# Fourier output weights: the even/odd row sums of the first two chunks move from GpSimd to VectorE, with the ScalarE and VectorE order adjusted

A Trainium2 kernel in raw Bass, reviewed for correctness before it was run.

## The reference

~~~python
import math
import jax, jax.numpy as jnp
from jax import lax
import numpy as np
D_MODEL = 1024
BATCH = 1
SEQ = 512
DEPTH = 1
CHUNK = 64
Q_BLOCK = 128
PLE_DIM = 256
D_MIX = D_MODEL
D_ATTN = D_MIX // 2
D_CONV = D_MIX - D_ATTN
N_HEADS_A = 4
HEAD_DIM_V = D_ATTN // N_HEADS_A
HEAD_DIM_QK = HEAD_DIM_V // 2
CONV_WIDTH = 3
N_IN_PARTS = 8
D_IN = 4 * D_ATTN + 4 * D_CONV
EPS = 1e-6
SUBLN_EPS = 1e-5
def rms_norm(x, gain, eps=EPS):
    xf = x.astype(jnp.float32)
    y = xf * lax.rsqrt(jnp.mean(xf * xf, axis=-1, keepdims=True) + eps)
    return (y * gain.astype(jnp.float32)).astype(x.dtype)
def alibi_slopes(n_heads):
    return jnp.exp2(-8.0 * jnp.arange(1, n_heads + 1, dtype=jnp.float32) / n_heads)
def diff_attention(q, k, v, lam, slopes):
    seq = q.shape[1]
    scale = HEAD_DIM_QK ** -0.5
    outs = []
    for q0 in range(0, seq, Q_BLOCK):
        k_end = q0 + Q_BLOCK
        t = jnp.arange(q0, k_end)
        s = jnp.arange(k_end)
        scores = jnp.einsum('bqhmd,bkhmd->bhmqk', q[:, q0:k_end], k[:, :k_end]).astype(jnp.float32) * scale
        dist = jnp.abs(t[:, None] - s[None, :]).astype(jnp.float32)
        allowed = (s[None, :] // CHUNK) <= (t[:, None] // CHUNK)
        bias = jnp.where(allowed[None], -slopes[:, None, None] * dist[None], -jnp.inf)
        probs = jax.nn.softmax(scores + bias[None, :, None], axis=-1)
        weights = probs[:, :, 0] - lam * probs[:, :, 1]
        outs.append(jnp.einsum('bhqk,bkhd->bqhd', weights.astype(v.dtype), v[:, :k_end]))
    return jnp.concatenate(outs, axis=1)
def first_inputs(seed: int = 0) -> dict:
    key = jax.random.key(seed)
    ks = jax.random.split(key, 16)
    f32 = jnp.float32
    x = jax.random.normal(ks[0], (BATCH, SEQ, D_MODEL), f32)
    p = jax.random.normal(ks[1], (DEPTH, BATCH, SEQ, PLE_DIM), f32)
    pre_norm_gain = 1.0 + 0.02 * jax.random.normal(ks[2], (DEPTH, D_MODEL), f32)
    w_in = jax.random.normal(ks[3], (DEPTH, D_MODEL, D_IN), f32) * D_MODEL ** -0.5
    lambda_q1 = 0.1 * jax.random.normal(ks[4], (DEPTH, HEAD_DIM_QK), f32)
    lambda_k1 = 0.1 * jax.random.normal(ks[5], (DEPTH, HEAD_DIM_QK), f32)
    lambda_q2 = 0.1 * jax.random.normal(ks[6], (DEPTH, HEAD_DIM_QK), f32)
    lambda_k2 = 0.1 * jax.random.normal(ks[7], (DEPTH, HEAD_DIM_QK), f32)
    subln_gain = 1.0 + 0.02 * jax.random.normal(ks[8], (DEPTH, HEAD_DIM_V), f32)
    conv_w = jax.random.normal(ks[9], (DEPTH, CONV_WIDTH, D_CONV), f32) * CONV_WIDTH ** -0.5
    w_out = jax.random.normal(ks[10], (DEPTH, D_MIX, D_MODEL), f32) * D_MIX ** -0.5
    post_norm_gain = 1.0 + 0.02 * jax.random.normal(ks[11], (DEPTH, D_MODEL), f32)
    w_ple_proj = jax.random.normal(ks[12], (DEPTH, PLE_DIM, D_MODEL), f32) * PLE_DIM ** -0.5
    ple_norm_gain = 1.0 + 0.02 * jax.random.normal(ks[13], (DEPTH, D_MODEL), f32)
    w_ple_gate = jax.random.normal(ks[14], (DEPTH, D_MODEL, D_MODEL), f32) * D_MODEL ** -0.5
    return {"x": x, "p": p, "pre_norm_gain": pre_norm_gain, "w_in": w_in,
            "lambda_q1": lambda_q1, "lambda_k1": lambda_k1, "lambda_q2": lambda_q2,
            "lambda_k2": lambda_k2, "subln_gain": subln_gain, "conv_w": conv_w,
            "w_out": w_out, "post_norm_gain": post_norm_gain, "w_ple_proj": w_ple_proj,
            "ple_norm_gain": ple_norm_gain, "w_ple_gate": w_ple_gate}
def first_block(x, p, pre_norm_gain, w_in, lambda_q1, lambda_k1, lambda_q2, lambda_k2,
              subln_gain, conv_w, w_out, post_norm_gain, w_ple_proj, ple_norm_gain, w_ple_gate):
    bsz, seq, _ = x.shape
    slopes = alibi_slopes(N_HEADS_A)
    for i in range(DEPTH):
        lambda_init = 0.8 - 0.6 * math.exp(-0.3 * i)
        h = rms_norm(x, pre_norm_gain[i])
        proj = h @ w_in[i]
        q, k, v, z_a, b_gate, c_gate, u, z_c = jnp.split(proj, N_IN_PARTS, axis=-1)
        q = q.reshape(bsz, seq, N_HEADS_A, 2, HEAD_DIM_QK)
        k = k.reshape(bsz, seq, N_HEADS_A, 2, HEAD_DIM_QK)
        v = v.reshape(bsz, seq, N_HEADS_A, HEAD_DIM_V)
        lam = (jnp.exp(jnp.sum((lambda_q1[i] * lambda_k1[i]).astype(jnp.float32)))
               - jnp.exp(jnp.sum((lambda_q2[i] * lambda_k2[i]).astype(jnp.float32)))
               + lambda_init)
        attn = diff_attention(q, k, v, lam, slopes)
        attn = rms_norm(attn, subln_gain[i], SUBLN_EPS) * (1.0 - lambda_init)
        attn = attn.reshape(bsz, seq, D_ATTN) * jax.nn.silu(z_a)
        g = c_gate * u
        g_pad = jnp.pad(g, ((0, 0), (CONV_WIDTH - 1, 0), (0, 0)))
        conv = conv_w[i, 0] * g_pad[:, 0:seq]
        for j in range(1, CONV_WIDTH):
            conv = conv + conv_w[i, j] * g_pad[:, j:j + seq]
        conv_out = b_gate * conv * jax.nn.silu(z_c)
        mixed = jnp.concatenate([attn, conv_out], axis=-1) @ w_out[i]
        x = x + rms_norm(mixed, post_norm_gain[i])
        e = rms_norm(p[i] @ w_ple_proj[i], ple_norm_gain[i])
        x = x + jax.nn.sigmoid(x @ w_ple_gate[i]) * e
    return x
DEPTH_2 = 2
N_MIXERS = 2
FOURIER_GROUPS = 4
FOURIER_GROUP_DIM = D_MODEL // FOURIER_GROUPS
RET_HEADS = 4
RET_QK_DIM = D_MODEL // RET_HEADS
RET_V_DIM = 2 * RET_QK_DIM
RET_CHUNK = 128
ROPE_BASE = 10000.0
D_FF = -(-8 * D_MODEL // (3 * 256)) * 256
def rmsnorm(x, g):
    xf = x.astype(jnp.float32)
    y = xf * lax.rsqrt(jnp.mean(xf * xf, axis=-1, keepdims=True) + EPS)
    return (y * g.astype(jnp.float32)).astype(x.dtype)
def modulate(h, shift, scale):
    return h * (1.0 + scale[:, None, :]) + shift[:, None, :]
def fourier_mixer(h, w_o):
    B, S, D = h.shape
    hg = h.astype(jnp.float32).reshape(B, S, FOURIER_GROUPS, FOURIER_GROUP_DIM)
    f = jnp.fft.fftn(hg, axes=(1, 3), norm="ortho").real.astype(h.dtype)
    return f.reshape(B, S, D) @ w_o
def rotary(x, pos):
    half = x.shape[-1] // 2
    inv_freq = ROPE_BASE ** (-jnp.arange(half, dtype=jnp.float32) / half)
    ang = pos[:, None] * inv_freq[None, :]
    cos, sin = jnp.cos(ang), jnp.sin(ang)
    x1, x2 = x[..., :half], x[..., half:]
    return jnp.concatenate([x1 * cos - x2 * sin, x1 * sin + x2 * cos], axis=-1)
def chunk_retention(q, k, v, log_gamma, inclusive):
    B, H, S, dk = q.shape
    dv = v.shape[-1]
    C = RET_CHUNK
    N = S // C
    to_chunks = lambda a: jnp.moveaxis(a.reshape(B, H, N, C, a.shape[-1]), 2, 0)
    qc, kc, vc = to_chunks(q), to_chunks(k), to_chunks(v)
    t = jnp.arange(C)
    diff = t[:, None] - t[None, :]
    mask = (diff >= 0) if inclusive else (diff > 0)
    lg = log_gamma.astype(jnp.float32)[:, None, None]
    dmask = jnp.where(mask, jnp.exp(jnp.where(mask, diff, 0).astype(jnp.float32) * lg), 0.0)
    tf = t.astype(jnp.float32)[None, :, None]
    q_decay = jnp.exp((tf + 1.0) * lg)
    k_decay = jnp.exp((C - 1.0 - tf) * lg)
    chunk_decay = jnp.exp(C * lg)
    def step(R, xs):
        qb, kb, vb = xs
        scores = jnp.einsum('bhtd,bhsd->bhts', qb, kb) * dmask
        inner = jnp.einsum('bhts,bhsv->bhtv', scores, vb)
        cross = jnp.einsum('bhtd,bhdv->bhtv', qb, R) * q_decay
        R = R * chunk_decay + jnp.einsum('bhsd,bhsv->bhdv', kb * k_decay, vb)
        return R, inner + cross
    R0 = jnp.zeros((B, H, dk, dv), jnp.float32)
    _, out = lax.scan(step, R0, (qc, kc, vc))
    return jnp.moveaxis(out, 0, 2).reshape(B, H, S, dv)
def retention_mixer(h, w_in, w_out, log_g_fwd, log_g_bwd):
    B, S, _ = h.shape
    H, dk, dv = RET_HEADS, RET_QK_DIM, RET_V_DIM
    proj = h @ w_in
    q, k, v, g = jnp.split(proj, [H * dk, 2 * H * dk, 2 * H * dk + H * dv], axis=-1)
    heads = lambda a, d: a.astype(jnp.float32).reshape(B, S, H, d).transpose(0, 2, 1, 3)
    pos = jnp.arange(S, dtype=jnp.float32)
    q = rotary(heads(q, dk), pos)
    k = rotary(heads(k, dk), pos) * (dk ** -0.5)
    v = heads(v, dv)
    y_fwd = chunk_retention(q, k, v, log_g_fwd, True)
    flip = lambda a: jnp.flip(a, axis=2)
    y_bwd = flip(chunk_retention(flip(q), flip(k), flip(v), log_g_bwd, False))
    y = y_fwd + y_bwd
    mu = jnp.mean(y, axis=-1, keepdims=True)
    var = jnp.mean(jnp.square(y - mu), axis=-1, keepdims=True)
    y = (y - mu) * lax.rsqrt(var + EPS)
    y = y.transpose(0, 2, 1, 3).reshape(B, S, H * dv).astype(h.dtype)
    return (jax.nn.silu(g) * y) @ w_out
def swiglu(h, w_in, w_out):
    gate, up = jnp.split(h @ w_in, 2, axis=-1)
    return (jax.nn.silu(gate) * up) @ w_out
def second_inputs(seed: int = 0) -> dict:
    key = jax.random.key(seed)
    ks = jax.random.split(key, 14)
    D, F = D_MODEL, D_FF
    n_four = len(range(0, DEPTH_2, N_MIXERS))
    n_ret = len(range(1, DEPTH_2, N_MIXERS))
    ret_in_w = 2 * RET_HEADS * RET_QK_DIM + 2 * RET_HEADS * RET_V_DIM
    ret_v_w = RET_HEADS * RET_V_DIM
    nrm = lambda k, shape, s: jax.random.normal(k, shape, jnp.float32) * s
    return {
        "x": nrm(ks[0], (BATCH, SEQ, D), 1.0),
        "c": nrm(ks[1], (BATCH, D), 1.0),
        "w_ada": nrm(ks[2], (DEPTH_2, D, 6 * D), 0.5 * D ** -0.5),
        "b_ada": nrm(ks[3], (DEPTH_2, 6 * D), 0.01),
        "norm_mix_g": 1.0 + nrm(ks[4], (DEPTH_2, D), 0.02),
        "norm_ffn_g": 1.0 + nrm(ks[5], (DEPTH_2, D), 0.02),
        "w_fourier_out": nrm(ks[6], (n_four, D, D), D ** -0.5),
        "w_ret_in": nrm(ks[7], (n_ret, D, ret_in_w), D ** -0.5),
        "w_ret_out": nrm(ks[8], (n_ret, ret_v_w, D), ret_v_w ** -0.5),
        "w_ffn_in": nrm(ks[9], (DEPTH_2, D, 2 * F), D ** -0.5),
        "w_ffn_out": nrm(ks[10], (DEPTH_2, F, D), F ** -0.5),
        "final_norm_g": 1.0 + nrm(ks[11], (D,), 0.02),
        "w_ada_final": nrm(ks[12], (D, 2 * D), 0.5 * D ** -0.5),
        "b_ada_final": nrm(ks[13], (2 * D,), 0.01),
    }
def second_block(x, c, w_ada, b_ada, norm_mix_g, norm_ffn_g, w_fourier_out, w_ret_in, w_ret_out,
              w_ffn_in, w_ffn_out, final_norm_g, w_ada_final, b_ada_final):
    hidx = jnp.arange(RET_HEADS, dtype=jnp.float32)
    log_g_fwd = jnp.log1p(-jnp.exp2(-5.0 - hidx))
    log_g_bwd = jnp.flip(log_g_fwd)
    c_act = jax.nn.silu(c)
    for i in range(DEPTH_2):
        mod = c_act @ w_ada[i] + b_ada[i]
        sh1, sc1, g1, sh2, sc2, g2 = jnp.split(mod, 6, axis=-1)
        h = modulate(rmsnorm(x, norm_mix_g[i]), sh1, sc1)
        j = i // N_MIXERS
        if i % N_MIXERS == 0:
            m = fourier_mixer(h, w_fourier_out[j])
        else:
            m = retention_mixer(h, w_ret_in[j], w_ret_out[j], log_g_fwd, log_g_bwd)
        x = x + g1[:, None, :] * m
        h = modulate(rmsnorm(x, norm_ffn_g[i]), sh2, sc2)
        x = x + g2[:, None, :] * swiglu(h, w_ffn_in[i], w_ffn_out[i])
    shf, scf = jnp.split(c_act @ w_ada_final + b_ada_final, 2, axis=-1)
    return modulate(rmsnorm(x, final_norm_g), shf, scf)
def setup_inputs(seed=0):
    out = dict(first_inputs(seed))
    for name, value in second_inputs(seed + 1).items():
        if name != "x":
            out[name + "_2"] = value
    return out
def reference(
    x, p, pre_norm_gain, w_in, lambda_q1, lambda_k1, lambda_q2, lambda_k2, subln_gain, conv_w,
    w_out, post_norm_gain, w_ple_proj, ple_norm_gain, w_ple_gate, c_2, w_ada_2, b_ada_2,
    norm_mix_g_2, norm_ffn_g_2, w_fourier_out_2, w_ret_in_2, w_ret_out_2, w_ffn_in_2,
    w_ffn_out_2, final_norm_g_2, w_ada_final_2, b_ada_final_2,
):
    x = first_block(
        x, p, pre_norm_gain, w_in, lambda_q1, lambda_k1, lambda_q2, lambda_k2, subln_gain,
        conv_w, w_out, post_norm_gain, w_ple_proj, ple_norm_gain, w_ple_gate,
    )
    return second_block(
        x, c_2, w_ada_2, b_ada_2, norm_mix_g_2, norm_ffn_g_2, w_fourier_out_2, w_ret_in_2,
        w_ret_out_2, w_ffn_in_2, w_ffn_out_2, final_norm_g_2, w_ada_final_2, b_ada_final_2,
    )
_drawn_inputs = setup_inputs
def setup_inputs(seed=0):
    import zlib
    import numpy as np
    out = dict(_drawn_inputs(seed))
    spreads = {}
    factors = {'lambda_k1': 4.164,
     'lambda_q2': 4.39,
     'subln_gain': 6.354,
     'post_norm_gain': 4.275,
     'ple_norm_gain': 7.597,
     'b_ada_2': 5.312,
     'norm_mix_g_2': 44.333,
     'norm_ffn_g_2': 8.0,
     'final_norm_g_2': 8.049,
     'b_ada_final_2': 4.289}
    for name, (base, spread) in spreads.items():
        noise = np.random.default_rng([zlib.crc32(name.encode()), seed]).standard_normal(out[name].shape)
        drawn = base * np.exp(spread * noise) if base else spread * noise
        out[name] = __import__('jax').numpy.asarray(drawn.astype(out[name].dtype))
    for name, factor in factors.items():
        out[name] = (out[name] * factor).astype(out[name].dtype)
    return out
~~~

## The kernel before

This version passed the check below.

Parts that the change does not touch are left out, as marked.

~~~python
import concourse.bass as bass
from concourse import mybir
from contextlib import ExitStack
P = 128
S = 512
D = 1024
KD = D // P
NH = 4
FF = 2816
FT = FF // P
NF = S // 2 + 2
HALF = (12, FT - 12)
TB = S // P
RING = 4
QUARTERS = 4
QW = 1024 // QUARTERS
LAM_INIT = 0.2
HT = S // 2
KH = 4
WARM = 10
SPLIT = {4: (6, 7), 5: (7,), 6: (4, 5, 6, 7), 7: (6, 7)}
SPLIT_AT = {4: 0, 5: 2, 6: 3, 7: 7}
MIDDLE = {4: 4, 5: 4, 6: 6, 7: 6}
N_ADA = 14
ADA_RING = 2
ADA_LAG = 6
COL = {}
NCOL = 0
# ... lines 29 to 42 left out
ATT_KS = (0, 1, 2, 4, 5, 6, 7, 3)
CH = {}
_c = 0
for _name, _n in (("body", 8 * NH), ("out", 8), ("ple", 2), ("gate", 8), ("dft1", 1), ("dft2", 2), ("fout", 8),
                  ("up0a", 24), ("down0a", 12), ("up0b", 20), ("down0b", 10),
                  ("ret", 12), ("retbody", 16 * (NH - 1)), ("retout", 4),
# ... lines 49 to 51 left out
N_LOAD = _c
N_CHUNK = N_LOAD + 2
TI = {}
_c = 0
for _name, _n in (("body", 8 * NH), ("out", 8), ("ple", 8), ("gate", 8), ("dft1", 8), ("dft2", 8), ("fout", 8),
                  ("up0a", 24), ("down0a", 8), ("up0b", 20), ("down0b", 8),
                  ("ret", 20), ("retbody", 28 * (NH - 1)), ("retout", 8),
# ... lines 59 to 61 left out
BANK, TURN = [], []
_turns = [0] * 7
for _t in range(_c):
    BANK.append(_t % RING)
for _t in range(TI["out"], TI["up0a"]):
    BANK[_t] = (0, 1, 2, 5, 6, 3, 4)[(_t - TI["out"]) % 7]
for _name, _order in (("fout", (4, 3, 0, 1, 2, 5, 6, 4)), ("down0a", (4, 5, 0, 1, 2, 3, 4, 5)), ("down0b", (4, 5, 0, 1, 2, 3, 4, 5)),
                      ("down1a", (4, 5, 0, 1, 2, 3, 4, 5)), ("down1b", (4, 5, 0, 1, 2, 3, 4, 5))):
    for _m, _b in enumerate(_order):
# ... lines 71 to 77 left out
AUX = {}
# ... lines 79 to 97 left out
def build(nc, W, ADA, XT, PT, COLS, DIST, ROPE, DECAY, OUT):
    fp32, f32r = mybir.dt.float32, mybir.dt.float32r
    ALU, ACT, AX = mybir.AluOpType, mybir.ActivationFunctionType, mybir.AxisListType
    ctx = ExitStack()
    with ctx:
        def sb(name, shape, dt=fp32):
            return ctx.enter_context(nc.sbuf_tensor(name, shape, dt))
        def sem(name):
            return ctx.enter_context(nc.semaphore(name))
        w_raw = sb("w_raw", [P, RING, 1024])
        w_hi = sb("w_hi", [P, RING, 1024], f32r)
        w_lo = sb("w_lo", [P, RING, 1024], f32r)
        ada_raw = sb("ada_raw", [P, ADA_RING, 1024])
        ada_acc = sb("ada_acc", [P, 1024])
        X = sb("X", [P, KD, S])
# ... lines 113 to 131 left out
        banks = ctx.enter_context(nc.psum_tensor("banks", [P, 8, 512], fp32))
# ... lines 133 to 153 left out
        SC = area(6, 4).rearrange("p (u m) s -> p u m s", m=2)
        WT = area(10, 2)
        CG = area(12)
        G = scr[:, 13 * S:14 * S + 2]
        lamt = scr[:, 15 * S:15 * S + 256]
        MIX, E = area(0, 8), area(8, 8)
        PV = scr[:, 16 * S:18 * S]
        XH, XL = b_hi, b_lo
        MID = S // 2 + 1
# ... lines 163 to 168 left out
        KQ = ada_raw[:, :, :].rearrange("p a (b s) -> p (a b) s", s=S)
        T2 = area(0, 2)
        SG = area(2, 2)
        HD = area(4, 2)
# ... lines 173 to 176 left out
        FM = area(0, 4)
        EDGE_W = area(4, 2).rearrange("p k s -> p (k s)")
        EVEN = S // 2 + 2
        edge_hi, edge_lo = (b[:, 10, 0:EVEN] for b in (b_hi, b_lo))
        def edge_rows(buf, m):
            return buf[:, 1 + 2 * (m // 4), m % 4 * P:(m % 4 + 1) * P]
        def fout_blocks(n, odd):
            slot = w_raw[:, (CH["fout"] + n) % RING, :]
            if n < 3:
                return slot[:, odd * S:(odd + 1) * S]
            return slot.rearrange("p (b two j) -> p b two j", two=2, j=P)[:, :, odd, :]
        GG, Y = area(0, 4), area(4, 4)
        COS, SIN = area(8), area(9)
        DEC = scr[:, 10 * S:10 * S + 896]
        RT = area(12, 4)
        VR = area(16, 2)
        raw_in = [sem(f"raw_in{s}") for s in range(RING)]
        whi = sem("whi")
        wlo = sem("wlo")
        w_used = sem("w_used")
        ada_in = [sem(f"ada_in{s}") for s in range(ADA_RING)]
        ada_sum, ada_folded = sem("ada_sum"), sem("ada_folded")
        ada_moved, ada_made = sem("ada_moved"), sem("ada_made")
        x_in = [sem(f"x_in{m}") for m in range(KD)]
        first_in, first_hi, rest_in, start_hi = sem("first_in"), sem("first_hi"), sem("rest_in"), sem("start_hi")
        cols_in, p_in, dist_in, rope_in, dec_in = (
            sem(n) for n in ("cols_in", "p_in", "dist_in", "rope_in", "dec_in"))
        const = sem("const")
        link_s = sem("dve_link")
        tile_ready, raw_ready, z_ready = sem("tile_ready"), sem("raw_ready"), sem("z_ready")
        pre_sum = sem("pre_sum")
        bank_read = [sem(f"bank_read{b}") for b in range(7)]
        aux_ready, aux_free = sem("aux_ready"), sem("aux_free")
        sq_ready, sq_added, r_ready = sem("sq_ready"), sem("sq_added"), sem("r_ready")
        res_done = sem("res_done")
        h_ready, h_hi, a_ready = sem("h_ready"), sem("h_hi"), sem("a_ready")
        lam_in, lam_e = sem("lam_in"), sem("lam_e")
        qk_scaled, qk_high = sem("qk_scaled"), sem("qk_high")
        za_t, sc_ready, sc_read, nm_ready, ex_ready, w_ready = (
            sem(n) for n in ("za_t", "sc_ready", "sc_read", "nm_ready", "ex_ready", "w_ready"))
        o_sum_hi, o_sum_lo = sem("o_sum_hi"), sem("o_sum_lo")
        v_hi, wt_hi, pv_ready, o_copied, o_sq, o_r, o_out, mix_hi, mix_ready = (
            sem(n) for n in ("v_hi", "wt_hi", "pv_ready", "o_copied", "o_sq", "o_r", "o_out", "mix_hi",
                             "mix_ready"))
        zc_t, cv_out = sem("zc_t"), sem("cv_out")
        y_sum, y_rest, sum_hi, sum_lo = (sem(n) for n in ("y_sum", "y_rest", "sum_hi", "sum_lo"))
        p_hi, p_ready = sem("p_hi"), sem("p_ready")
        x_new, xg_hi, xg_ready, e_ready = (sem(n) for n in ("x_new", "xg_hi", "xg_ready", "e_ready"))
        gt_s, xh, xl, shift_hi, shift_ready = (
            sem(n) for n in ("gt_s", "xh", "xl", "shift_hi", "shift_ready"))
        z_hi, sine_hi, cos_fixed, cos_hi, edge_fixed, edge_hi_made, edge_shift = (
            sem(n) for n in ("z_hi", "sine_hi", "cos_fixed", "cos_hi", "edge_fixed", "edge_hi_made", "edge_shift"))
        edge_zero, edge_in, edge_w_hi, edge_w, w_sum, even_sum = (
            sem(n) for n in ("edge_zero", "edge_in", "edge_w_hi", "edge_w", "w_sum", "even_sum"))
        half_ready, half_read, half_sq, half_sum, half_stats, half_ln, half_r = (
            sem(n) for n in ("half_ready", "half_read", "half_sq", "half_sum", "half_stats", "half_ln", "half_r"))
        half_h, half_hi, half_a, half_scaled, half_done, fin = (
            sem(n) for n in ("half_h", "half_hi", "half_a", "half_scaled", "half_done", "fin"))
        hid_t, hid_hi, hid_ready = (sem(n) for n in ("hid_t", "hid_hi", "hid_ready"))
        signs, mid_ready, z_mirrored, z_sum, sine_done = (
            sem(n) for n in ("signs", "mid_ready", "z_mirrored", "z_sum", "sine_done"))
        x_scaled, x_done = sem("x_scaled"), sem("x_done")
        rot, rot_hi, rot_ready, v_mean, vv_hi, v_ready, gg_t, pd, pd_hi, y_sq, y_qs, y_r, y_f, y_hi, y_ready = (
            sem(n) for n in ("rot", "rot_hi", "rot_ready", "v_mean", "vv_hi", "v_ready", "gg_t", "pd", "pd_hi",
                             "y_sq", "y_qs", "y_r", "y_f", "y_hi", "y_ready"))
        out_done, e_ln, post_ln = sem("out_done"), sem("e_ln"), sem("post_ln")
        block = ctx.enter_context(nc.Block())
        def key_rows(buf):
            return buf[:, 9:12, :].rearrange("p k s -> p (k s)")
        def query_block(buf, b):
            rows = key_rows(buf).rearrange("p (s q) -> p s q", q=3 * P)
            return rows[:, 0:b + 1, b * P:(b + 1) * P] if b < 3 else rows[:, 1:4, 0:P]
        def key_row(s):
            return slice(7 * P, 8 * P) if s == 3 else slice(S * s, S * s + S - P * s)
        def score_at(b):
            return slice(P, 3 * P) if b == 1 else slice(0, (b + 1) * P)
        NORMS = dict(pre=0, post=1, ple=2, four=3, ffn0=4, rnorm=5, ffn1=6, final=7)
        def col(name, n=0, k=1):
            return cols[:, COL[name] + n:COL[name] + n + k]
        def added(v):
            return (0, 6, 13)[v]
        FRONT, BACK = slice(0, HT), slice(HT, S)
        front_tile = {4: TI["fout"] + 1, 6: TI["retout"], 7: TI["down1b"] + 2}
        def front_of(v, m):
            n = SPLIT[v].index(m)
            return banks[:, BANK[front_tile[v] + n] if v in front_tile else 6, FRONT]
        def back_of(t):
            return banks[:, BANK[t], BACK]
        def embedding_square(m):
            return banks[:, BANK[TI["ple"] + 6 + m % 2], :] if m else sqsum[:, :]
# ... lines 267 to 278 left out
        def _(sp):
            def load_w(at, c, first=False):
                if not first:
                    sp.wait_ge(wlo, at.pieces(c - RING + 1))
                r = c + min(max(c - CH["dft2"], 0), 2)
                src = W[r] if at.i is None else W[bass.ds(at("chunk", r), 1), :, :].rearrange("a p n -> (a p) n")
                sp.dma_start(w_raw[:, c % RING, :], src).then_inc(raw_in[c % RING], 16)
            def load_ada(at, a, first=False):
                if not first:
# ... lines 288 to 291 left out
            def load(at, k):
                load_w(at, pos[0], at.i is None and pos[0] < RING)
                pos[0] += 1
                for _ in range(k):
# ... lines 296 to 313 left out
            sp.dma_start(w_raw[:, 0, 0:HT * 2], W[0][:, 0:HT * 2]).then_inc(first_in, 16)
            sp.dma_start(w_raw[:, 0, HT * 2:], W[0][:, HT * 2:]).then_inc(raw_in[0], 16)
            pos[0] = 1
            load_x(1, 2)
# ... lines 318 to 331 left out
            straight(0, 0)
            sp.wait_ge(edge_zero, 1)
            r0, step = CH["fout"] + 2, P // NH
            for g in range(NH - 1):
                sp.dma_start(EDGE_W[step * g:step * g + 1, 0:S], W[r0 + g][0:1, S:2 * S]).then_inc(edge_in, 16)
            pairs = W[r0 + NH - 1][0:1, :].rearrange("o (m two j) -> o m two j", two=2, j=P)
            sp.dma_start(EDGE_W[step * (NH - 1):step * (NH - 1) + 1, 0:S].rearrange("o (m j) -> o m j", j=P),
                         pairs[:, :, 1, :]).then_inc(edge_in, 16)
            for m in range(NH, KD):
                pairs = W[r0 + m][0:1, :].rearrange("o (g two j) -> o g two j", two=2, j=P)
                for g in range(NH):
                    sp.dma_start(EDGE_W[step * g:step * g + 1, m * P:(m + 1) * P],
                                 pairs[:, g, 1, :]).then_inc(edge_in, 16)
            until(CH["up0a"] + 10)
            turns(7 * KD // 4, 4, 1)
# ... lines 347 to 350 left out
            for done, count, part, first, last in ((half_done, 2, FRONT, 0, 2), (half_done, 4, FRONT, 2, 4),
                                                   (half_done, 6, FRONT, 4, 6), (fin, 2, FRONT, 6, 8),
                                                   (x_done, 2, BACK, 0, 2),
                                                   (x_done, 4, BACK, 2, 4), (fin, 4, BACK, 5, 7),
                                                   (fin, 5, BACK, 7, 8)):
                sp.wait_ge(done, count)
                sp.dma_start(OUT[:, first:last, part], X[:, first:last, part]).then_inc(out_done, 16)
            sp.wait_ge(out_done, 9 * 16)
        @block.gpsimd
        def _(pool):
            def lo_part(at, c, first=False):
                pool.wait_ge(whi, at("chunk", c + 1))
                for q in range(QUARTERS):
                    part = slice(q * QW, (q + 1) * QW)
                    pool.tensor_tensor(w_lo[:, c % RING, part], w_raw[:, c % RING, part],
                                       w_hi[:, c % RING, part].bitcast(fp32), ALU.subtract).then_inc(wlo, 1)
            for c in range(2):
                for q in range(QUARTERS):
                    if q % 2 == 0:
                        pool.wait_ge(*((whi, c + 1) if q else (first_hi if c else start_hi, 1)))
                    part = slice(q * QW, (q + 1) * QW)
                    pool.tensor_tensor(w_lo[:, c, part], w_raw[:, c, part], w_hi[:, c, part].bitcast(fp32),
                                       ALU.subtract).then_inc(wlo, 1)
            for c in range(2, 4):
                lo_part(flat, c)
            def lo_parts(first, last):
                n = (last - first) // 4
                with pool.Fori(0, n) as i:
                    at = At(i, chunk=4)
                    for s in range(4):
                        lo_part(at, first + s)
                for c in range(first + 4 * n, last):
                    lo_part(flat, c)
            lo_parts(4, CH["fout"])
            pool.wait_ge(xl, KD)
            pool.memset(EDGE_W, 0.0).then_inc(edge_zero, 1)
            for n in range(2):
                c = CH["fout"] + n
                even, odd = fout_blocks(n, 0), fout_blocks(n, 1)
                pool.wait_ge(raw_in[c % RING], 16 * (c // RING + 1))
                pool.memset(odd[0:1, :], 0.0).then_inc(even_sum, 1)
                pool.wait_ge(even_sum, 3 * n + 1)
                pool.tensor_tensor(even, even, odd, ALU.add).then_inc(even_sum, 1)
                pool.wait_ge(even_sum, 3 * n + 2)
                pool.tensor_tensor(odd, odd, odd, ALU.add).then_inc(even_sum, 1)
                pool.wait_ge(even_sum, 3 * n + 3)
                pool.tensor_tensor(odd, odd, even, ALU.subtract).then_inc(w_sum, 1)
            lo_parts(CH["fout"], N_LOAD)
        @block.scalar
        def _(act):
            act.dma_start(cols[:, early_cols], COLS[:, early_cols]).then_inc(cols_in, 16)
            def split_w(at, c, first=False, free=False):
                if c >= N_LOAD:
                    return
                if at.i is None and 0 <= c - CH["fout"] < KD:
                    act.wait_ge(w_sum, c - CH["fout"] + 1)
                else:
                    act.wait_ge(raw_in[c % RING], at("slot", 16 * (c // RING + 1)))
                if not first and not free:
                    act.wait_ge(w_used, at("chunk", c - RING + 1))
                act.activation(w_hi[:, c % RING, :], w_raw[:, c % RING, :], ACT.Copy).then_inc(whi, 1)
            def square(at, v, m, src):
                if m >= 3:
                    act.wait_ge(sq_added, added(v) + m - 2)
                dst = sqsum[:, :] if m == 0 else sq[:, m % 2, :]
                act.activation(dst, src, ACT.Square).then_inc(sq_ready, 1)
            def rsqrt(u, n, eps, done, at=flat):
                act.preload_act_table_set("natural_log_exp_and_others")
                act.wait_ge(aux_ready, at("aux", u + 1))
                act.activation(rinv[:, :], aux, ACT.Ln, bias=eps, scale=1.0 / n).then_inc(aux_free, 1)
                act.wait_ge(aux_free, at("aux", u + 1))
                act.activation(rinv[:, :], rinv[:, :], ACT.Exp, scale=-0.5).then_inc(done, 1)
            def vector(g):
                return lambda m: mod[:, KD * g + m:KD * g + m + 1]
            def ada_move(g, at=flat):
                _, part, quads = turned_home(g)
                quads = quads.rearrange("p (f b) -> p f b", b=4)
                act.wait_ge(ada_folded, at("vector", g + 2))
                for b in range(4):
                    for q in range(4):
                        ins = act.activation(quads[32 * q:32 * q + 32, :, b], part[32 * b:32 * b + 32, q:32:4], ACT.Copy)
                ins.then_inc(ada_moved, 1)
            def split_squares(v):
# ... lines 434 to 488 left out
            def halves(c):
                if c:
                    act.activation(w_hi[:, c, 0:HT * 2], w_raw[:, c, 0:HT * 2], ACT.Copy).then_inc(first_hi, 1)
                act.wait_ge(raw_in[c], 16)
                act.activation(w_hi[:, c, HT * 2:], w_raw[:, c, HT * 2:], ACT.Copy).then_inc(whi, 1)
            for m in range(KD):
# ... lines 495 to 499 left out
                if m == 2:
                    act.wait_ge(raw_in[1], 16)
                    halves(1)
                if m == 5:
# ... lines 504 to 657 left out
                    act.wait_ge(e_ln, 1)
                    act.activation(aux, rinv[:, :], ACT.Exp, scale=-0.5).then_inc(r_ready, 1)
                if n == 3:
                    for m in range(4):
                        gate_tile(m)
                        if m == 0:
                            split_w(flat, c0 + n + 4)
                    for m in range(3):
                        gate_post(m)
                if n > 3:
                    gate_tile(n)
                    gate_post(n - 1)
            gate_post(KD - 1)
            act.preload_act_table_set("natural_log_exp_and_others")
            act.wait_ge(aux_ready, AUX["four"] + 1)
            act.activation(rcol[:, :], aux[:, 0:TB], ACT.Ln, bias=eps6, scale=1.0 / D).then_inc(aux_free, 1)
            act.wait_ge(aux_free, AUX["four"] + 1)
            act.activation(rcol[:, :], rcol[:, :], ACT.Exp, scale=-0.5).then_inc(r_ready, 1)
            act.wait_ge(r_ready, NORMS["four"] + 1)
            c0, t1 = CH["dft1"], TI["dft1"]
            def mirrored(g):
                wait_tile(act, flat, t1 + 2 * g + 1)
                src, dst = banks[:, BANK[t1 + 2 * g + 1], :], FM[:, g % 2, :]
                act.activation(dst[:, 2 * P:S], src[:, 2 * P:S], ACT.Identity, bias=zero, scale=rcol[:, 3:4])
                if g == 0:
                    act.wait_ge(mid_ready, 1)
                act.activation(dst[:, 0:2 * P], src[:, 0:2 * P], ACT.Identity, bias=zero, scale=r_mid)
                act.activation(half_hi_row[0:1, 2 * P * g:2 * P * g + P + 1], src[0:1, 0:P + 1], ACT.Identity,
                               bias=zero[0:1], scale=rcol[0:1, 2:3]).then_inc(z_mirrored, 1)
            def sums_hi(g):
                act.wait_ge(z_sum, g + 1)
                act.activation(a_hi[:, 2 * g, :], banks[:, BANK[t1 + 2 * g], :], ACT.Copy).then_inc(z_hi, 1)
            mirrored(0)
            for g in range(1, NH):
                mirrored(g)
                sums_hi(g - 1)
            split_w(flat, c0 + 3)
            sums_hi(NH - 1)
            c0, t0 = CH["dft2"], TI["dft2"]
            def sine_high(g):
                act.wait_ge(sine_done, g + 1)
                act.activation(b_hi[:, 2 * g + 1, 0:2 * P], banks[:, BANK[t0 + 2 * g], 0:2 * P], ACT.Identity,
                               scale=but0, bias=zero).then_inc(sine_hi, 1)
            def cosine_high(g):
                act.wait_ge(cos_fixed, g + 1)
                act.activation(b_hi[:, 2 * g, 0:EVEN], banks[:, BANK[t0 + 2 * g + 1], 0:EVEN],
                               ACT.Copy).then_inc(cos_hi, 1)
            sine_high(0)
            act.wait_ge(aux_free, AUX["fshift"] + 1)
            for g in range(NH):
                step = P // NH
                ins = act.activation(shift_edge[step * g:step * g + 1, :], corr[0:1, NH + g:NH + g + 1], ACT.Copy)
            ins.then_inc(edge_shift, 1)
            cosine_high(0)
            sine_high(1)
            split_w(flat, c0 + 3, free=True)
            cosine_high(1)
            sine_high(2)
            cosine_high(2)
            sine_high(3)
            act.wait_ge(edge_fixed, 1)
            step = P // NH * (NH - 1) + 1
            act.activation(edge_hi[0:step, :], aux[0:step, 0:EVEN], ACT.Copy).then_inc(edge_hi_made, 1)
            split_w(flat, c0 + 4)
            cosine_high(3)
            act.wait_ge(edge_in, 16 * (NH + NH * NH))
            act.activation(a_hi[:, 1, :], EDGE_W[:, 0:S], ACT.Copy)
            act.activation(a_hi[:, 3, :], EDGE_W[:, S:2 * S], ACT.Copy).then_inc(edge_w_hi, 1)
            split_w(flat, c0 + 5)
            c0, t0 = CH["fout"], TI["fout"]
            act.preload_act_table_set("natural_log_exp_and_others")
            split_w(flat, c0 + 4)
            split_w(flat, c0 + 5)
            ada_move(4)
# ... lines 732 to 793 left out
            def down_last(K, m):
                order = gemm_order(K, KD)
                return max(n for n, (k, mm) in enumerate(order) if mm == m) // 8
            swiglu(0, 5, TI["fout"])
            act.dma_start(scr[:, 8 * S:10 * S], ROPE).then_inc(rope_in, 16)
            split_norm(5, 2, AUX["rnorm"], TI["down0b"], vector(6), CH["ret"])
# ... lines 800 to 855 left out
            RB = dict(chunk=16, slot=64, tile=28, bank=4, aux=1, four=4, three=3, one=1)
# ... lines 857 to 892 left out
        def _(dve):
# ... lines 894 to 930 left out
                    return
                dve.wait_ge(sq_ready, 8 * v + m + 1)
                if m >= 2:
                    dve.wait_ge(sq_added, added(v) + m - 1)
                dve.tensor_tensor(sqsum[:, :], sqsum[:, :], sq[:, m % 2, :], ALU.add).then_inc(sq_added, 1)
            def add_sums(m, tokens, sums, gate):
                x = X[:, m, tokens]
                return dve.scalar_tensor_tensor(out=x, in0=banks[:, BANK[TI["fout"] + m], sums], scalar=gate[:, m:m + 1],
                                                in1=x, op0=ALU.mult, op1=ALU.add)
            g_plus, g_minus = mod[:, 2 * KD:3 * KD], gs[:, 0:KD]
            half = S // 2
            def fourier_front(m):
                wait_tile(dve, flat, TI["fout"] + m)
                link(add_sums(m, FRONT, slice(0, half), g_plus))
                return add_sums(m, slice(1, half), slice(half + 1, S), g_plus)
            def fourier_back(m):
                link(add_sums(m, BACK, slice(half, 0, -1), g_plus))
                return add_sums(m, slice(half + 1, S), slice(S - 1, half, -1), g_minus)
            def fourier_tile(m):
                t = TI["fout"] + m
                wait_tile(dve, flat, t)
                for ins in (add_sums(m, FRONT, slice(0, half), g_plus), add_sums(m, BACK, slice(half, 0, -1), g_plus)):
                    ins.then_inc(link_s, 1)
                dve.wait_ge(link_s, linked[0] + 1)
                add_sums(m, slice(1, half), slice(half + 1, S), g_plus)
                linked[0] += 2
                dve.wait_ge(link_s, linked[0])
                ins = add_sums(m, slice(half + 1, S), slice(S - 1, half, -1), g_minus)
                if m:
                    ins.then_inc(res_done, 1)
                else:
                    read_out(ins, t)
            def row_sums(n):
                c = CH["fout"] + n
                even, odd = fout_blocks(n, 0), fout_blocks(n, 1)
                dve.wait_ge(raw_in[c % RING], 16 * (c // RING + 1))
                dve.wait_ge(w_sum, n)
                link(dve.scalar_tensor_tensor(out=even, in0=odd, scalar=but0, in1=even, op0=ALU.mult, op1=ALU.add))
                dve.scalar_tensor_tensor(out=odd, in0=odd, scalar=twice_but0, in1=even, op0=ALU.mult,
                                         op1=ALU.subtract).then_inc(w_sum, 1)
            def front_tile_made(v, m, g):
                if v == 4:
                    fourier_front(m).then_inc(half_read, 1)
                    return
                dve.wait_ge(half_ready, SPLIT_AT[v] + SPLIT[v].index(m) + 1)
                dve.scalar_tensor_tensor(out=X[:, m, FRONT], in0=front_of(v, m),
                                         scalar=mod[:, KD * g + m:KD * g + m + 1], in1=X[:, m, FRONT],
                                         op0=ALU.mult, op1=ALU.add).then_inc(half_read, 1)
            def back_tile_made(v, t0, m, g):
                if v == 4:
                    fourier_back(m).then_inc(res_done, 1)
                    return
                wait_tile(dve, flat, t0 + m)
                dve.scalar_tensor_tensor(out=X[:, m, BACK], in0=back_of(t0 + m),
                                         scalar=mod[:, KD * g + m:KD * g + m + 1], in1=X[:, m, BACK],
                                         op0=ALU.mult, op1=ALU.add).then_inc(res_done, 1)
            def add_full(v, t0, m):
                dve.wait_ge(sq_ready, 8 * v + m + 1)
                wait_read(dve, flat, t0 + m - 1)
                read_out(dve.tensor_tensor(sqsum[:, :], sqsum[:, :], banks[:, BANK[t0 + m], :], ALU.add), t0 + m)
            def add_front(v, t0, m):
                n = SPLIT_AT[v] + SPLIT[v].index(m) + 1
                dve.wait_ge(half_sq, n)
                if m == SPLIT[v][0]:
                    wait_read(dve, flat, t0 + m - 1)
                else:
                    dve.wait_ge(half_sum, n - 1)
                dve.tensor_tensor(sqsum[:, FRONT], sqsum[:, FRONT], front_of(v, m), ALU.add).then_inc(half_sum, 1)
            def add_back(v, t0, m):
                dve.wait_ge(sq_ready, 8 * v + m + 1)
                wait_read(dve, flat, t0 + m - 1)
                read_out(dve.tensor_tensor(sqsum[:, BACK], sqsum[:, BACK], back_of(t0 + m), ALU.add), t0 + m)
            def front_end(v, t0, g):
# ... lines 1004 to 1362 left out
                                                  op0=ALU.mult, op1=ALU.subtract), td + 2 * g + 1)
            def sums_lo(g):
                dve.wait_ge(z_hi, g + 1)
                read_out(dve.tensor_tensor(a_lo[:, 2 * g, :], banks[:, BANK[td + 2 * g], :],
                                           a_hi[:, 2 * g, :].bitcast(fp32), ALU.subtract), td + 2 * g)
            token_pairs(0)
            for g in range(1, NH):
                token_pairs(g)
                sums_lo(g - 1)
            dve.wait_ge(aux_ready, AUX["fshift"] + 1)
            first, edge = (aux[:, 2 * NH * n:2 * NH * (n + 1)].rearrange("p (g n) -> p g n", n=2) for n in range(2))
            link(dve.tensor_reduce(corr[:, 0:NH], first, AX.X, ALU.add))
            link(dve.tensor_copy(corr[:, NH:2 * NH], corr[:, 0:NH]))
            dve.tensor_reduce(corr[0:1, NH:2 * NH], edge[0:1], AX.X, ALU.add).then_inc(aux_free, 1)
            sums_lo(NH - 1)
            dve.wait_ge(aux_free, AUX["fshift"] + 1)
            t0 = TI["dft2"]
            def sine_low(g):
                t = t0 + 2 * g
                dve.wait_ge(sine_hi, g + 1)
                read_out(dve.scalar_tensor_tensor(out=b_lo[:, 2 * g + 1, 0:2 * P], in0=banks[:, BANK[t], 0:2 * P],
                                                  scalar=but0, in1=b_hi[:, 2 * g + 1, 0:2 * P].bitcast(fp32),
                                                  op0=ALU.mult, op1=ALU.subtract), t)
            def cosine_fix(g):
                t = t0 + 2 * g + 1
                wait_tile(dve, flat, t)
                sums = banks[:, BANK[t], :]
                dve.memset(sums[:, EVEN - 1:EVEN], 0.0)
                dve.tensor_tensor(sums[:, 0:1], sums[:, 0:1], corr[:, g:g + 1], ALU.add).then_inc(cos_fixed, 1)
            def cosine_low(g):
                t = t0 + 2 * g + 1
                dve.wait_ge(cos_hi, g + 1)
                read_out(dve.tensor_tensor(b_lo[:, 2 * g, 0:EVEN], banks[:, BANK[t], 0:EVEN],
                                           b_hi[:, 2 * g, 0:EVEN].bitcast(fp32), ALU.subtract), t)
            link(dve.tensor_scalar(g_minus, g_plus, -1.0, None, ALU.mult))
            rows = slice(0, P // NH * (NH - 1) + 1)
            row_sums(2)
            sine_low(0)
            cosine_fix(0)
            sine_low(1)
            cosine_low(0)
            cosine_fix(1)
            sine_low(2)
            cosine_low(1)
            cosine_fix(2)
            sine_low(3)
            cosine_low(2)
            row_sums(3)
            dve.wait_ge(aux_ready, AUX["edge"] + 1)
            dve.wait_ge(edge_shift, 1)
            dve.memset(aux[rows, EVEN - 1:EVEN], 0.0)
            dve.tensor_tensor(aux[rows, 0:1], aux[rows, 0:1], shift_edge[rows, :], ALU.add).then_inc(edge_fixed, 1)
            cosine_fix(3)
            dve.wait_ge(edge_hi_made, 1)
            dve.tensor_tensor(edge_lo[rows, :], aux[rows, 0:EVEN], edge_hi[rows, :].bitcast(fp32),
                              ALU.subtract).then_inc(aux_free, 1)
            cosine_low(3)
            dve.wait_ge(edge_w_hi, 1)
            for n in range(2):
                ins = dve.tensor_tensor(a_lo[:, 1 + 2 * n, :], EDGE_W[:, n * S:(n + 1) * S],
                                        a_hi[:, 1 + 2 * n, :].bitcast(fp32), ALU.subtract)
            ins.then_inc(edge_w, 1)
            t0 = TI["fout"]
            row_sums(4)
            row_sums(5)
            ada_fold(4)
            fourier_tile(0)
            fourier_tile(1)
            row_sums(6)
            ada_collect(4)
            dve.wait_ge(ada_made, 6)
            scale_columns(2, col("ffn", 0, KD), 4)
            fourier_tile(2)
            add_full(4, t0, 1)
            row_sums(7)
            fourier_tile(3)
            add_full(4, t0, 2)
            fourier_tile(4)
            add_full(4, t0, 3)
            fourier_tile(5)
            add_full(4, t0, 4)
            front_end(4, t0, 2)
            def up_body(at, t, j, steps_of_ada=0):
                for n in range(2):
                    dve.wait_ge(hid_t, at("hid", j + n + 1))
                    g, u = t + 2 * n, t + 2 * n + 1
                    read_out(dve.scalar_tensor_tensor(out=SG[:, n, :], in0=T2[:, n, :], scalar=1.0,
                                                      in1=banks[:, BANK[g], :], op0=ALU.add, op1=ALU.mult), g)
                    wait_tile(dve, at, t + 2 * n + 1)
                    wait_read(dve, at, t + 2 * n)
                    read_out(dve.tensor_tensor(HD[:, n, :], SG[:, n, :], banks[:, BANK[u], :], ALU.mult), u)
                    dve.wait_ge(hid_hi, at("hid", j + n + 1))
                    k = j % FT % HALF[0] + n
                    if at.i is None:
# ... lines 1457 to 1627 left out
            PER = dict(tile=28, bank=4, aux=1, four=4, three=3, one=1, sixteen=16)
# ... lines 1629 to 1676 left out
        def _(pe):
            pos = [0, 0]
            def chunk_begins(at, width, fine=False, waits=True):
                c, q = pos
                slot = c % RING
                begins = q == 0
                if not waits:
# ... lines 1684 to 1950 left out
            t0, c0 = TI["dft1"], CH["dft1"]
            slot = c0 % RING
            def rinv_columns():
                wait_read(pe, flat, TI["gate"] + KD - 1)
# ... lines 1955 to 2000 left out
            def table(h, cos):
# ... lines 2002 to 2005 left out
                w = slice(h * S, h * S + NF)
                return w_hi[:, c % RING, w], w_lo[:, c % RING, w]
            def token_sums(out, z_hi, z_lo, h, cos, used, last):
                wh, wl = table(h, cos)
# ... lines 2010 to 2050 left out
            def fourier_out(t0, ts):
                seen, opened = set(), set()
                for k, m in gemm_order(KD, KD):
# ... lines 2054 to 2072 left out
                    if k == KD - 1:
                        if m == 0:
                            pe.wait_ge(aux_free, AUX["edge"] + 1)
                            pe.wait_ge(edge_w, 1)
                        hi, lo = (edge_rows(a, m) for a in (a_hi, a_lo))
                        out = bank[:, 0:EVEN]
# ... lines 2079 to 2091 left out
            cosine_sums(NH - 1)
            pos[0] = CH["fout"]
            fourier_out(TI["fout"], TI["dft2"])
            def swiglu(layer, a_in, with_ada, v, t_in):
                for part, n_hid in zip("ab", HALF):
# ... lines 2097 to 2121 left out
                    gemm(flat, base_t, KD, range(n_hid), rhs_b, lambda k: pe.wait_ge(hid_ready, j + k + 1),
                         split=None if first else v)
            swiglu(0, 1, True, 5, TI["fout"])
            def token_major(at, t0):
                for k in range(KD):
# ... lines 2127 to 2177 left out
            PER = dict(chunk=16, tile=28, bank=4, aux=1, four=4, three=3, one=1)
# ... lines 2179 to 2255 left out
def kernel(**inputs):
# ... lines 2257 to 2281 left out
    data = dict(W=stream, ADA=np.ascontiguousarray(ada), XT=tokens(a["x"][0]), PT=tokens(a["p"][0, 0]),
                COLS=np.ascontiguousarray(cols), DIST=dist, ROPE=rope, DECAY=decay)
    nc = bacc.Bacc("TRN2", target_bir_lowering=False, num_devices=1)
    aps = {k: nc.dram_tensor(f"in_{k}", v.shape, mybir.dt.float32, kind="ExternalInput").ap() for k, v in data.items()}
    out = nc.dram_tensor("out", (P, KD, S), mybir.dt.float32, kind="ExternalOutput").ap()
# ... lines 2287 to 2291 left out
~~~

## The change

The Fourier output projection needs each weight chunk of the `fout` range folded into sums and differences of its even and odd blocks before it is split into high and low parts. GpSimd made the first two with four dependent instructions each, while VectorE made the other six with two. Now VectorE makes all eight through `row_sums`, so `even_sum` and the cross-engine wait on `w_sum` disappear. ScalarE finishes `sums_hi(NH - 1)` before it splits the first folded chunk, and the VectorE calls for chunks 2 and 3 move later to make room.

~~~diff
--- before.py
+++ after.py
@@ -225,10 +225,10 @@
         gt_s, xh, xl, shift_hi, shift_ready = (
             sem(n) for n in ("gt_s", "xh", "xl", "shift_hi", "shift_ready"))
         z_hi, sine_hi, cos_fixed, cos_hi, edge_fixed, edge_hi_made, edge_shift = (
             sem(n) for n in ("z_hi", "sine_hi", "cos_fixed", "cos_hi", "edge_fixed", "edge_hi_made", "edge_shift"))
-        edge_zero, edge_in, edge_w_hi, edge_w, w_sum, even_sum = (
-            sem(n) for n in ("edge_zero", "edge_in", "edge_w_hi", "edge_w", "w_sum", "even_sum"))
+        edge_zero, edge_in, edge_w_hi, edge_w, w_sum = (
+            sem(n) for n in ("edge_zero", "edge_in", "edge_w_hi", "edge_w", "w_sum"))
         half_ready, half_read, half_sq, half_sum, half_stats, half_ln, half_r = (
             sem(n) for n in ("half_ready", "half_read", "half_sq", "half_sum", "half_stats", "half_ln", "half_r"))
         half_h, half_hi, half_a, half_scaled, half_done, fin = (
             sem(n) for n in ("half_h", "half_hi", "half_a", "half_scaled", "half_done", "fin"))
@@ -383,19 +383,8 @@
                     lo_part(flat, c)
             lo_parts(4, CH["fout"])
             pool.wait_ge(xl, KD)
             pool.memset(EDGE_W, 0.0).then_inc(edge_zero, 1)
-            for n in range(2):
-                c = CH["fout"] + n
-                even, odd = fout_blocks(n, 0), fout_blocks(n, 1)
-                pool.wait_ge(raw_in[c % RING], 16 * (c // RING + 1))
-                pool.memset(odd[0:1, :], 0.0).then_inc(even_sum, 1)
-                pool.wait_ge(even_sum, 3 * n + 1)
-                pool.tensor_tensor(even, even, odd, ALU.add).then_inc(even_sum, 1)
-                pool.wait_ge(even_sum, 3 * n + 2)
-                pool.tensor_tensor(odd, odd, odd, ALU.add).then_inc(even_sum, 1)
-                pool.wait_ge(even_sum, 3 * n + 3)
-                pool.tensor_tensor(odd, odd, even, ALU.subtract).then_inc(w_sum, 1)
             lo_parts(CH["fout"], N_LOAD)
         @block.scalar
         def _(act):
             act.dma_start(cols[:, early_cols], COLS[:, early_cols]).then_inc(cols_in, 16)
@@ -690,10 +679,10 @@
             mirrored(0)
             for g in range(1, NH):
                 mirrored(g)
                 sums_hi(g - 1)
+            sums_hi(NH - 1)
             split_w(flat, c0 + 3)
-            sums_hi(NH - 1)
             c0, t0 = CH["dft2"], TI["dft2"]
             def sine_high(g):
                 act.wait_ge(sine_done, g + 1)
                 act.activation(b_hi[:, 2 * g + 1, 0:2 * P], banks[:, BANK[t0 + 2 * g], 0:2 * P], ACT.Identity,
@@ -963,9 +952,8 @@
             def row_sums(n):
                 c = CH["fout"] + n
                 even, odd = fout_blocks(n, 0), fout_blocks(n, 1)
                 dve.wait_ge(raw_in[c % RING], 16 * (c // RING + 1))
-                dve.wait_ge(w_sum, n)
                 link(dve.scalar_tensor_tensor(out=even, in0=odd, scalar=but0, in1=even, op0=ALU.mult, op1=ALU.add))
                 dve.scalar_tensor_tensor(out=odd, in0=odd, scalar=twice_but0, in1=even, op0=ALU.mult,
                                          op1=ALU.subtract).then_inc(w_sum, 1)
             def front_tile_made(v, m, g):
@@ -1395,9 +1383,10 @@
                 read_out(dve.tensor_tensor(b_lo[:, 2 * g, 0:EVEN], banks[:, BANK[t], 0:EVEN],
                                            b_hi[:, 2 * g, 0:EVEN].bitcast(fp32), ALU.subtract), t)
             link(dve.tensor_scalar(g_minus, g_plus, -1.0, None, ALU.mult))
             rows = slice(0, P // NH * (NH - 1) + 1)
-            row_sums(2)
+            for n in range(2):
+                row_sums(n)
             sine_low(0)
             cosine_fix(0)
             sine_low(1)
             cosine_low(0)
@@ -1406,9 +1395,9 @@
             cosine_low(1)
             cosine_fix(2)
             sine_low(3)
             cosine_low(2)
-            row_sums(3)
+            row_sums(2)
             dve.wait_ge(aux_ready, AUX["edge"] + 1)
             dve.wait_ge(edge_shift, 1)
             dve.memset(aux[rows, EVEN - 1:EVEN], 0.0)
             dve.tensor_tensor(aux[rows, 0:1], aux[rows, 0:1], shift_edge[rows, :], ALU.add).then_inc(edge_fixed, 1)
@@ -1416,8 +1405,9 @@
             dve.wait_ge(edge_hi_made, 1)
             dve.tensor_tensor(edge_lo[rows, :], aux[rows, 0:EVEN], edge_hi[rows, :].bitcast(fp32),
                               ALU.subtract).then_inc(aux_free, 1)
             cosine_low(3)
+            row_sums(3)
             dve.wait_ge(edge_w_hi, 1)
             for n in range(2):
                 ins = dve.tensor_tensor(a_lo[:, 1 + 2 * n, :], EDGE_W[:, n * S:(n + 1) * S],
                                         a_hi[:, 1 + 2 * n, :].bitcast(fp32), ALU.subtract)
~~~

## The check

The check is the build for the chip, then a run in the instruction-level simulator with its race detector on. The run must end, and the outputs must be finite and agree with the reference within bounds. The ways it can end:

A. it passes
B. a data race: two accesses to the same memory (SBUF, PSUM or DRAM) that nothing orders, a PSUM bank conflict among them
C. a semaphore race: a wait that different increments can meet, or an increment or clear that is not ordered with a wait and can change what the wait sees
D. deadlock or hang: instructions wait on each other for ever, whether the build finds the cycle, the simulator stops, or the run times out
E. NaN or inf turns up in an output or on the way
F. wrong values: finite, but they differ from the reference by more than the check allows
G. a read of memory that was never written or still holds another tile's data, or an access out of bounds
H. the build refuses the kernel: no space, an operand or instruction that the hardware rules do not allow, or a check of the builder such as low-precision accumulation
I. the chip stops the program with an error

## The review, before the run

Write F for `CH["fout"]`. From the chunk table, `dft1` = F-3 and `dft2` = F-2 and F-1. ScalarE therefore splits F at `c0 + 3` of `dft1`, and F+1, F+2 and F+3 at `c0 + 3..5` of `dft2`.

**Deadlock, the main risk.** ScalarE's split of F waits for `w_sum` 1, which now comes from VectorE's `row_sums(0)`. VectorE gets there only after `sums_lo(NH - 1)`, which waits for `z_hi` 4. With the old ScalarE order this would be a cycle. The change puts `sums_hi(NH - 1)` before `split_w(flat, c0 + 3)`, so `z_hi` reaches 4 first.

VectorE also waits for `aux_ready` of `fshift` before `row_sums(0)`. The only ScalarE step between the split of F and its own `aux_free` wait is `sine_high(0)`. That step produces `b_hi` for the later projection, and its VectorE partner `sine_low(0)` already came after the `fshift` wait. TensorE's `fshift` work should not need it.

The other splits, in order:
- F+1 needs `w_sum` 2. `row_sums(1)` precedes `sine_low(0)`, and ScalarE's `sine_high(0)`, `cosine_high(0)` and `sine_high(1)` need nothing from a later split.
- F+2 needs `w_sum` 3. `row_sums(2)` precedes the `edge_fixed` increment that ScalarE awaits just before that split.
- F+3 needs `w_sum` 4. `row_sums(3)` follows `cosine_low(3)`, whose `cos_hi` 4 precedes the split, and it stands before VectorE's wait on `edge_w_hi`.
- F+4 to F+7 keep their places.

**Loads.** The old code waited for raw chunk F+2 at the very point where VectorE now waits for F and F+1. SP loads those two earlier, so the demand on SP is weaker. Chunks 2 and 3 are awaited later than before. F and F+1 need `wlo` of F-4 and F-3, both inside `lo_parts(4, CH["fout"])`. `edge_zero` depends only on those parts and on `xl`.

**Races on `w_raw`.** The DMA lands and VectorE waits `raw_in[c % RING]` at 16·(c // RING + 1). VectorE folds the chunk, ScalarE waits `w_sum`, GpSimd waits `whi`, and SP waits `wlo` before reloading the slot. GpSimd's dropped `raw_in` wait is covered by that chain. VectorE's overwrite is ordered after the slot's previous readers through SP's `wlo` wait and the DMA. `row_sums(4)` already relied on the same path.

**Semaphores.** `w_sum` now has one incrementing engine and rises 1 to 8 in program order, so dropping `wait_ge(w_sum, n)` is sound. `even_sum` has no use left in the code shown. The two added `link` calls go through the same helper, which keeps the count in `linked[0]`.

**Same-engine hazard.** The Trainium skill's VectorE page says its drain does not make a read after a write safe. The second instruction reads `even`, and `link` orders it after the first. Any four consecutive chunks use different slots.

**Values.** GpSimd zeroed row 0 of `odd`, then made even+odd and 2·odd−even'. `row_sums` uses `but0` and `twice_but0` to do the same, and doubling is exact. Row 0 gives even and −even both ways. For n < 3 both paths use the same contiguous `fout_blocks` halves, as chunk 2 already did.

**Earlier `sums_hi(3)`.** It waits for `z_sum` 4 and writes `a_hi[:, 6, :]`, under the same ordering as the three earlier groups. It needs nothing from the skipped split.

**EDGE_W.** It still runs from the GpSimd memset through `edge_zero`, the DMAs, `edge_in`, ScalarE and `edge_w_hi` to VectorE. No step used the removed GpSimd increments.

The place that deserves the least trust is the three-engine ordering from `sums_hi(3)` through `fshift` to the split of F, because TensorE's `fshift` code is not shown.

A 91%, B 2%, C 1%, D 4%, E 0.3%, F 1%, G 0.3%, H 0.3%, I 0.1%.

Forecast: A

## The result

The version passed the check. It also gave the right result on a Trainium2 chip.

## An earlier try

An earlier version of this change deadlocked:

~~~text
DeadlockException: Deadlock detected!
simulate(): machine quiescent with 27 timeline(s) still parked — deadlock:
  core 0 I-10572: parked on SemWait { wait: SyncWait { sync_type: semaphore, id: 105, ant_name: Some("wlo"), wait_mode: sem_ge_reg, wait_value: None, wait_reg: Some("SP_tmp_242") }, receive_overhead_ns: 0 }
  core 0 I-1135: parked on SemWait { wait: SyncWait { sync_type: semaphore, id: 201, ant_name: Some("w_sum"), wait_mode: sem_ge_imm, wait_value: Some(1), wait_reg: None }, receive_overhead_ns: 4 }
  core 0 I-3160: parked on SemWait { wait: SyncWait { sync_type: semaphore, id: 190, ant_name: Some("z_hi"), wait_mode: sem_ge_imm, wait_value: Some(4), wait_reg: None }, receive_overhead_ns: 7 }
  core 0 I-3162: parked on DeviceAcquire { device: Engine { engine: DVE, component: WAIT_STAGE }, role: OTHER, parts: DeviceParts { mask: 65535, mode: 0 } }
  core 0 I-3164: parked on DeviceAcquire { device: Engine { engine: DVE, component: WAIT_STAGE }, role: OTHER, parts: DeviceParts { mask: 65535, mode: 0 } }
  core 0 I-6000: parked on DeviceAcquire { device: Engine { engine: PE, component: WAIT_STAGE }, role: OTHER, parts: DeviceParts { mask: 65535, mode: 0 } }
[cut]
~~~

From that version to this one:

~~~diff
--- before.py
+++ after.py
@@ -674,20 +674,20 @@
                 act.activation(half_hi_row[0:1, 2 * P * g:2 * P * g + P + 1], src[0:1, 0:P + 1], ACT.Identity,
                                bias=zero[0:1], scale=rcol[0:1, 2:3]).then_inc(z_mirrored, 1)
             def sums_hi(g):
                 act.wait_ge(z_sum, g + 1)
                 act.activation(a_hi[:, 2 * g, :], banks[:, BANK[t1 + 2 * g], :], ACT.Copy).then_inc(z_hi, 1)
             mirrored(0)
             for g in range(1, NH):
                 mirrored(g)
                 sums_hi(g - 1)
+            sums_hi(NH - 1)
             split_w(flat, c0 + 3)
-            sums_hi(NH - 1)
             c0, t0 = CH["dft2"], TI["dft2"]
             def sine_high(g):
                 act.wait_ge(sine_done, g + 1)
                 act.activation(b_hi[:, 2 * g + 1, 0:2 * P], banks[:, BANK[t0 + 2 * g], 0:2 * P], ACT.Identity,
                                scale=but0, bias=zero).then_inc(sine_hi, 1)
             def cosine_high(g):
                 act.wait_ge(cos_fixed, g + 1)
                 act.activation(b_hi[:, 2 * g, 0:EVEN], banks[:, BANK[t0 + 2 * g + 1], 0:EVEN],
                                ACT.Copy).then_inc(cos_hi, 1)
~~~

## Which parts matter

Each of these was run through the same check:

- the change without its part at lines 229 to 230 (from `edge_zero, edge_in, edge_w_hi, edge_w, w_sum, even_sum = (`) of the kernel before: passed the check
- the change without its part at lines 967 to 967 (from `dve.wait_ge(w_sum, n)`) of the kernel before: passed the check

## Why

Write F for `CH["fout"]`. The chunk table gives `dft1` one chunk and `dft2` two, so the split at `c0 + 3` of `dft1` is the split of F.

**The order on ScalarE decides it, and the earlier try shows this.** Before the change, GpSimd raised `w_sum` to 1 without needing the fourth `z_hi`. ScalarE could therefore wait for it before that increment, as the version before did. Now `w_sum` 1 comes from `row_sums(0)` on VectorE.

In the earlier try ScalarE ran `sums_hi(2)`, then `split_w(flat, c0 + 3)`, then `sums_hi(NH - 1)`. VectorE ran `sums_lo(NH - 1)`, then `row_sums(0)`. ScalarE stopped at the split, waiting for `w_sum` 1, and VectorE's increment stood behind `sums_lo(NH - 1)`. VectorE stopped there on `dve.wait_ge(z_hi, g + 1)`, and ScalarE's fourth `z_hi` increment stood behind the split.

The log shows both ends: I-1135 is parked on `w_sum` with `wait_value: Some(1)`, and I-3160 on `z_hi` with `wait_value: Some(4)`. I-3162 and I-3164 are parked on VectorE's wait stage, which fits I-3160 being VectorE's. The wait on `wlo` fits as a consequence: GpSimd makes the low part of F only after `whi`, and SP reloads only after `wlo`. The diff from that try to this version swaps those two ScalarE lines and nothing else, and this version passes.

**The same log bears on the `fshift` question.** VectorE waits for `AUX["fshift"] + 1` before `sums_lo(NH - 1)`. If I-3160 is that wait on `z_hi`, VectorE had passed `fshift` while ScalarE was still stuck before the split of F. On that reading the `fshift` work needs neither that split nor `sine_high(0)`.

**The later splits have limits of the same form (not run).**
- `row_sums(0)` must precede `sine_low(0)`, because `sine_high(0)` follows the split of F.
- `row_sums(1)` must precede `sine_low(2)`, because `sine_high(2)` follows the split of F+1.
- `row_sums(2)` must precede `cosine_low(3)`, because `cosine_high(3)` follows the split of F+2.

The new order meets all three. `row_sums(3)` has more room: the split of F+3 comes after ScalarE has raised `cos_hi` to 4 and raised `edge_w_hi`.

**Counts.** Each `row_sums` adds one to `w_sum`, and VectorE calls them in order 0 to 7. ScalarE's `act.wait_ge(w_sum, c - CH["fout"] + 1)` is therefore met only once its chunk has been folded. The run that kept `dve.wait_ge(w_sum, n)` also passed: with a single producer, `row_sums(n)` would wait only for its own earlier increments. The run that kept `even_sum` declared passed too, so that part is only tidying.

**Memory.** VectorE waits `raw_in[c % RING]`, and `link` orders the write of `even` before the second instruction reads it. `w_sum` orders ScalarE's read, `whi` orders GpSimd's, and `wlo` orders SP's reload of the slot.

**Values.** For chunks 0 and 1, GpSimd zeroed row 0 of `odd` and formed even+odd and 2·odd minus that sum. `row_sums` gives the same if `but0` is 0 in row 0 and 1 elsewhere, and `twice_but0` is its double. Their definitions are left out; chunks 2 to 7 already used them, and the outputs agree.

**Not settled.** No run left out the GpSimd removal or the moved `row_sums` calls one at a time. No timing is shown, so whether the change saves time is open.

## On a chip

The version also gave the right result on a Trainium2 chip. One point to check for the chip is the same-engine read of `even` just after it is written: the Trainium skill's page "VectorE: DVE Perf Modes" says the pipeline drain does not make such a read safe, and the `link` semaphore covers it here. How much the two-input VectorE instructions and GpSimd delay each other on their shared SBUF port is not shown by any run.

## The review in hindsight

The forecast was right. The deciding step was "With the old ScalarE order this would be a cycle": it placed the `w_sum` wait before the fourth `z_hi` on ScalarE and the `z_hi` wait before `row_sums(0)` on VectorE. The log of the earlier try shows waits parked on both of those values.

The review left the `fshift` order as its least trusted place, since the TensorE code there is left out. The log of the earlier try supports its guess.

Two small points are looser than they look. For F+3 it counts as a reason that `row_sums(3)` "stands before VectorE's wait on `edge_w_hi`". ScalarE raises `edge_w_hi` before the split of F+3, so that order is not needed. "Row 0 gives even and −even both ways" assumes the contents of `but0`, which the printed code does not define; the firmer ground is that chunks 2 to 7 already used it.

## What to carry to other kernels

When work moves from one engine to another, its completion increment takes a new place in a different program order, so every waiter on that increment has to be checked again. For each waiter, list what its engine does only after the wait, and make sure the new producer needs none of it, directly or through another engine, before the increment. Here one swapped pair of lines on ScalarE separated a deadlock from a pass. A wait on the same engine's own earlier increments is not idle merely because program order puts them first: it may be what orders a read after a write, as `link` does here, so check which data it guards before dropping it. The dropped `dve.wait_ge(w_sum, n)` guarded no data that `raw_in` and `link` do not already order, and the check passed with it and without it.
